# A change to a kernel

A Trainium2 kernel in raw Bass. Each change is traced through the code before it is run; then its result is given, and at the end why.

## The inputs

From the reference program:

~~~python
D_MODEL = 1024
BATCH = 1
SEQ = 512
DEPTH = 2
N_MIXERS = 4
D_FF = 2816
NORM_EPS = 1e-6
N_SUBLAYERS = 3
N_ADA = 3 * N_SUBLAYERS
POOL_WINDOWS = (2, 4, 8, 16)
POOL_GROUP = D_MODEL // len(POOL_WINDOWS)
POOL_MAX_W = max(POOL_WINDOWS)
FOX_HEADS = 16
FOX_HEAD_DIM = D_MODEL // FOX_HEADS
FOX_BLOCK = 128
S5_GROUP = 16
S5_GROUPS = D_MODEL // S5_GROUP
S5_STATE = 64
S5_DT_MIN = 1e-3
S5_DT_MAX = 1e-1
CONV_WIDTH = 3
LAYERS_PER_MIXER = tuple(len(range(m, DEPTH, N_MIXERS)) for m in range(N_MIXERS))
HEAD_DIM = 64
A_HEADS = 8
B_HEADS = 4
DILATED_CONFIGS = ((128, 1), (512, 4), (2048, 16))
MAX_WINDOW = 2048
Q_BLOCK = 128
A_WIDTH = A_HEADS * HEAD_DIM
B_QK_WIDTH = B_HEADS * 2 * HEAD_DIM
B_V_WIDTH = B_HEADS * 2 * HEAD_DIM
ATTN_IN = 3 * A_WIDTH + 2 * B_QK_WIDTH + B_V_WIDTH
ATTN_OUT = A_WIDTH + B_V_WIDTH
ATTN_SPLITS = (A_WIDTH, 2 * A_WIDTH, 3 * A_WIDTH, 3 * A_WIDTH + B_QK_WIDTH, 3 * A_WIDTH + 2 * B_QK_WIDTH)
LRU_WIDTH = D_MODEL
LRU_BLOCKS = 8
def setup_inputs(seed=0):
    out = dict(first_inputs(seed))
    for name, value in second_inputs(seed + 1).items():
        if name != "x":
            out[name + "_2"] = value
    return out
def setup_inputs(seed=0):
    import zlib
    import numpy as np
    out = dict(_drawn_inputs(seed))
    spreads = {}
    factors = {'norm_g': 3.893,
     'pool_scale': 3.228,
     'fox_q_gain': 8.0,
     'fox_k_gain': 8.0,
     'attn_norm_2': 3.626,
     'a_q_norm_2': 32.708,
     'a_k_norm_2': 40.372,
     'b_q_norm_2': 7.292,
     'b_k_norm_2': 7.352,
     'b_sub_norm_2': 157.857,
     'b_lam_q1_2': 32.448,
     'b_lam_k1_2': 200.0,
     'rec_norm_2': 20.439,
     'rec_conv_b_2': 13.783,
     'rec_gate_a_b_2': 58.646,
     'rec_gate_x_b_2': 57.278,
     'ffn_norm_2': 18.45,
     'ffn_conv_b_2': 31.924}
    for name, (base, spread) in spreads.items():
        noise = np.random.default_rng([zlib.crc32(name.encode()), seed]).standard_normal(out[name].shape)
        drawn = base * np.exp(spread * noise) if base else spread * noise
        out[name] = __import__('jax').numpy.asarray(drawn.astype(out[name].dtype))
    for name, factor in factors.items():
        out[name] = (out[name] * factor).astype(out[name].dtype)
    return out
~~~

## The kernel

This version passes the check below. Parts that the changes do not touch are left out, as marked.

~~~python
from contextlib import ExitStack
import numpy as np
import concourse.bass as bass
from concourse import mybir
F32, F32R, BF16, I32 = mybir.dt.float32, mybir.dt.float32r, mybir.dt.bfloat16, mybir.dt.int32
ALU = mybir.AluOpType
ACT = mybir.ActivationFunctionType
S, D, KT = 512, 1024, 8
DFF, FFN2 = 2816, 3072
NSUB = 6
ADA = 3 * D
EPS = 1e-6
RING = 4
HEADS, HD = 16, 64
MASKED = -1e30
RSQRT_SEED = float(0x5F3759DF)
SEG = [0, 128, 384, 768, 1280]
QORDER = (0, 2, 1, 3)
SUM_SLOT, LAST_SLOT = 3, 2
PIECE = 768
NPIECE = ADA // PIECE
LOG1P = [1 / 3, 1 / 5, 1 / 7, 1 / 9, 1 / 11, 1 / 13, 1 / 15]
_COLS = [("c", KT), ("adab", NSUB * 24), ("ng", NSUB * KT), ("pscale", KT), ("attn_norm", KT), ("rec_norm", KT),
# ... lines 24 to 26 left out
COL, NCOL = {}, 0
# ... lines 28 to 53 left out
        st = dict(f, kind=kind, **at)
        plan.append(st)
        add = dict(c=0, g=0, n=0, x=0, e=0, cv=0, q=0, a=0, o=0)
# ... lines 57 to 82 left out
    for st, after in zip(plan, plan[1:] + [None]):
        st["next"] = after if after is not None and after["kind"] == "norm" else None
    return plan, at["c"]
def chunks_to(nt, t):
    return ((t + 1) * nt + 7) // 8
def build(nc, A, out, upto=None):
    plan, NCH = make_plan(upto)
    ctx = ExitStack()
    with ctx:
        def sb(name, shape, dt=F32, at=None):
            return (at or ctx).enter_context(nc.sbuf_tensor(name, shape, dt))
        def sem(name):
            return ctx.enter_context(nc.semaphore(name))
        raw = sb("raw", [128, RING, 1024])
        wh = sb("wh", [128, RING, 1024], F32R)
        wl = sb("wl", [128, RING, 1024], F32R)
        X = sb("X", [128, KT, S])
        HH = sb("HH", [128, KT, S], F32R)
        HL = sb("HL", [128, KT, S], F32R)
        with ExitStack() as hidden:
            AH = sb("AH", [128, 12, S], F32R, hidden)
            AL = sb("AL", [128, 12, S], F32R, hidden)
        arena = sb("arena", [128, 12 * 1024])
        acc = sb("acc", [128, 2, ADA])
        piece = sb("piece", [128, 2, PIECE])
        with ExitStack() as temps:
            WK = sb("WK", [128, 4, S], F32, temps)
            SG = sb("SG", [128, 2, S], F32, temps)
            PR = sb("PR", [128, 2, S], F32, temps)
            HT = sb("HT", [128, 2, S], F32, temps)
            PADS = sb("PADS", [128, 2, S + 16], F32, temps)
            sb("spare", [128, 224], F32, temps)
        SP_ = sb("SP_", [128, 2, 1280])
        PTS = sb("PTS", [128, 10, 128])
        TB = sb("TB", [128, 2, 1280])
# ... lines 118 to 125 left out
        cond = sb("cond", [128, KT])
        st4 = sb("st4", [128, 6, 4])
        sp4 = sb("sp4", [128, 8, KT])
        lam = sb("lam", [128, 8])
        gains = sb("gains", [128, 8])
        NM = sb("NM", [128, 2, 4])
        Z = sb("Z", [128, 4, 4])
        rz = sb("rz", [128, 2, 4])
        QB = arena[:, 0:4096].rearrange("p (k t) -> p k t", k=KT)
        KB = arena[:, 4096:8192].rearrange("p (k t) -> p k t", k=KT)
        VB = arena[:, 8192:12288].rearrange("p (k c) -> p k c", k=4)
        XIN = QB.rearrange("p k t -> p (k t)").rearrange("p (a c) -> p a c", a=4)
        ADA0 = arena[:, 4096:12288].rearrange("p (a c) -> p a c", a=4)
        OT = acc[:, 0, 0:1024].rearrange("p (s q w) -> p s q w", s=2, q=4)
        OTMP = acc[:, 0, 1024:1536].rearrange("p (q w) -> p q w", q=4)
        acc_tiles = acc[:, :, :].rearrange("p a c -> p (a c)").rearrange("p (k t) -> p k t", k=12)
        spare_tiles = piece[:, :, :].rearrange("p a c -> p (a c)").rearrange("p (k t) -> p k t", k=3)
        def lru_r(t):
            o = (4096 if t < 4 else 10240) + 512 * (t % 4)
            return arena[:, o:o + 512]
        def lru_i(t):
            return acc_tiles[:, t, :]
        def lru_t(t):
            return (SG if t % 4 < 2 else PR)[:, t % 2, :]
        def lru_a(t):
            return spare_tiles[:, t % 2, :]
        lru_x = spare_tiles[:, 2, :]
        def gelu_at(i):
            return acc_tiles[:, 8:12, :] if i == 0 else WK[:, :, :]
        PS = [ctx.enter_context(nc.psum_tensor(f"PS{i}", [128, 4, 512], F32)) for i in range(2)]
        def attend_bank(b, g):
            return PS[(g + b // 4) % 2][:, b % 4, :]
        negcum = nc.dram_tensor("negcum", (HEADS, S), F32, kind="Internal").ap()
        raw_full = [sem(f"raw_full{r}") for r in range(RING)]
        hi_done, lo_done, chunk_used, bank_free = sem("hi_done"), sem("lo_done"), sem("chunk_used"), sem("bank_free")
        par_in, x_in, const_done = sem("par_in"), sem("x_in"), sem("const_done")
        ada0_in = [sem(f"ada0_in{i}") for i in range(4)]
        piece_in = [sem("piece_in0"), sem("piece_in1")]
        cond_done, ada0_step, ada_ready, ada_sum, gate_read, pool_step = (sem("cond_done"), sem("ada0_step"), sem("ada_ready"),
                                                               sem("ada_sum"), sem("gate_read"), sem("pool_step"))
        xt_done, x_ready, sq_ready, sq_added, sq_used, root_ready, rb_ready = (sem("xt_done"), sem("x_ready"), sem("sq_ready"), sem("sq_added"),
                                                                     sem("sq_used"), sem("root_ready"), sem("rb_ready"))
        ht_done, hh_done, h_ready, vec_step, act_step = (sem("ht_done"), sem("hh_done"), sem("h_ready"),
                                                         sem("vec_step"), sem("act_step"))
# ... lines 170 to 189 left out
        def P(name, i=0, n=1):
            c = COL[name] + i
            return par[:, c:c + n]
        def attn_scales(fox):
            return [0, 0, 1, 1] if fox else [2, 3, 4, 5]
        def qk_dst(fox, i):
            if fox:
                return (QB if i < 2 else KB)[:, 4 * (i % 2):4 * (i % 2) + 4, :]
            return (QB if i % 2 == 0 else KB)[:, 4 * (i // 2):4 * (i // 2) + 4, :]
        block = ctx.enter_context(nc.Block())
        @block.sync
        def _(sp):
            sp.dma_start(par[:, :], A["params"]).then_inc(par_in, 16)
            sp.dma_start(ident[:, :], A["ident"]).then_inc(par_in, 16)
            sp.dma_start(maskf[:, :], A["mask"]).then_inc(par_in, 16)
            sp.dma_start(bones[:, :], A["bones"]).then_inc(par_in, 16)
            sp.dma_start(XIN, A["x"].rearrange("b (a p) c -> p (b a) c", p=128)).then_inc(x_in, 16)
            for k in range(KT):
                if k >= 4:
                    sp.wait_ge(ada0_step, k - 3)
                sp.dma_start(ADA0[:, k % 4, :], A["ada_w"][0, k * 128:(k + 1) * 128, 0:2 * D]).then_inc(ada0_in[k % 4], 16)
            def load(c, slot):
                sp.dma_start(raw[:, slot, :], A["stream"][c, :, :]).then_inc(raw_full[slot], 16)
            for c in range(min(RING, NCH)):
                load(c, c)
            rounds = NCH // RING
            if rounds > 1:
                with sp.Fori(1, rounds) as i:
                    for r in range(RING):
                        sp.wait_ge(lo_done, i * RING + (r + 1 - RING))
                        load(i * RING + r, r)
            for c in range(max(rounds, 1) * RING, NCH):
                sp.wait_ge(lo_done, c + 1 - RING)
                load(c, c % RING)
            for a in range(4):
                sp.wait_ge(out_rows, a + 1)
                sp.dma_start(out[0, a * 128:(a + 1) * 128, :], XIN[:, a, :]).then_inc(out_done, 16)
            sp.wait_ge(out_done, 64)
        @block.gpsimd
        def _(pl):
            pl.memset(ones[:, :], 1.0).then_inc(const_done, 1)
            pl.wait_ge(par_in, 64)
            pl.wait_ge(cond_done, 1)
            nsub = sum(1 for st in plan if st["kind"] == "norm" and st["s"] is not None)
            pieces = [(0, k, 2 * D + q * 512, 512) for k in range(KT) for q in range(2)]
            pieces += [(s, k, q * PIECE, PIECE) for s in range(1, nsub) for k in range(KT) for q in range(NPIECE)]
            def load_piece(m):
                if m >= 2:
                    pl.wait_ge(pool_step, 2 * (m - 1))
                s, k, c, n = pieces[m]
                layer, sub = s // 3, s % 3
                pl.dma_start(piece[:, m % 2, 0:n], A["ada_w"][layer, k * 128:(k + 1) * 128, sub * ADA + c:sub * ADA + c + n])\
                    .then_inc(piece_in[m % 2], 16)
            for m in range(2):
                load_piece(m)
            for m, (s, k, c, n) in enumerate(pieces):
                if k == 0 and c == 0 and s >= 2:
                    pl.wait_ge(ada_sum, 2 * (s - 1))
                w, a = piece[:, m % 2, 0:n], acc[:, s % 2, c:c + n]
                pl.wait_ge(piece_in[m % 2], 16 * (m // 2 + 1))
                pl.tensor_tensor(w, w, cond[:, k:k + 1].broadcast_to((128, n)), ALU.mult).then_inc(pool_step, 1)
                pl.wait_ge(pool_step, 2 * m + 1)
                if k == 0:
                    pl.tensor_copy(a, w).then_inc(pool_step, 1)
                else:
                    pl.tensor_tensor(a, a, w, ALU.add).then_inc(pool_step, 1)
                if k == KT - 1 and c + n == ADA:
                    pl.wait_ge(pool_step, 2 * m + 2)
                    pl.sem_inc(ada_ready, 1)
                if m + 2 < len(pieces):
                    load_piece(m + 2)
            for st in plan:
                if st["kind"] == "attend":
                    if st["fox"]:
                        pl.wait_ge(cum_done, 1)
                        pl.dma_start(negcum, HT[0:HEADS, 0, :]).then_inc(cum_out, 16)
                        pl.wait_ge(cum_out, 16)
                    for h in range(HEADS):
                        a = st["a"] + h
                        if h >= 2:
                            pl.wait_ge(s_ready, 4 * (a - 1))
                        elif h == 0:
                            pl.wait_ge(qk_done, 2 * (st["q"]))
                        if st["fox"]:
                            pl.dma_start(TB[:, a % 2, 0:S], negcum[h:h + 1, :].broadcast_to((128, S)))\
                                .then_inc(bias_in[a % 2], 16)
                        else:
                            hh = h if h < 8 else 8 + (h - 8) // 2
                            pl.dma_start(TB[:, a % 2, :], A["alibi"][hh, :, :]).then_inc(bias_in[a % 2], 16)
                if st["kind"] == "rec":
                    for t in range(KT):
                        pl.wait_ge(rc_ready, t + 1)
                        if t >= 1:
                            pl.wait_ge(ix_done, 2 * t)
                        pl.tensor_tensor(lru_x, AH[:, t, :].bitcast(F32), AL[:, t, :].bitcast(F32), ALU.add)\
                            .then_inc(ix_done, 1)
                        pl.wait_ge(gates_done, 2 * t + 2)
                        pl.wait_ge(ix_done, 2 * t + 1)
                        pl.tensor_tensor(lru_i(t), lru_i(t), lru_x, ALU.mult).then_inc(ix_done, 1)
        @block.scalar
        def _(act):
            at = dict(split=0)
            F = nc.scalar.activation
            def split(c, dc=0):
                r = c % RING
                act.wait_ge(raw_full[r], dc * 4 + 16 * (c // RING + 1))
                if c >= RING:
                    act.wait_ge(chunk_used, dc + (c + 1 - RING))
                F(wh[:, r, :], raw[:, r, :], ACT.Copy).then_inc(hi_done, 1)
            def split_until(n):
                while at["split"] < min(n, NCH):
                    split(at["split"])
                    at["split"] += 1
            def split_loop(n, dc):
                for c in range(at["split"], at["split"] + n):
                    split(c, dc)
# ... lines 306 to 313 left out
            def square(nm, k):
                n = nm["n"]
                if k % 4 < 3:
                    act.wait_ge(x_ready, nm["x"] - 6 + (k // 4) * 3 + k % 4 + 1)
                else:
                    act.wait_ge(bank_free, nm["g"] - 1 + k // 4)
                if 3 <= k <= 6:
                    act.wait_ge(sq_added, 6 * n + k - 2)
                slot = SUM_SLOT if k == 0 else LAST_SLOT if k == 7 else (k - 1) % 2
                F(WK[:, slot, :], X[:, k, :], ACT.Square).then_inc(sq_ready, 1)
            def tilewise_tail(st, c, nt):
                nm = st["next"]
                for t in range(4):
                    split_until(c + chunks_to(nt, t) + RING - 1)
                    if nm:
                        for k in (range(4) if t == 0 else ()):
                            square(nm, k)
                        square(nm, 4 + t)
                split_until(c + nt // 2 + RING)
            def head_exp(a, i):
                for m, qt in enumerate(QORDER):
                    act.wait_ge(s_ready, 4 * a + m + 1)
                    if m == 0 and i >= 4:
                        act.wait_ge(pv_read, a - 3)
                    seg = SP_[:, a % 2, SEG[qt]:SEG[qt + 1]]
                    F(seg, seg, ACT.Exp, bias=NM[:, a % 2, qt:qt + 1], scale=-1.0,
                      accum_out=Z[:, a % 4, qt:qt + 1]).then_inc(p_ready, 1)
            def hidden_group(st, e, g, c_end, cv, j, dt, it):
# ... lines 342 to 344 left out
                else:
                    for t in range(4):
# ... lines 347 to 349 left out
                        else:
                            w2 = par[:, bass.ds(it * 32 + (col + 2), 1)]
                            b = par[:, bass.ds(it * 32 + (col + 3), 1)]
                        F(WK[:, t, :], PS[g % 2][:, t, :], ACT.Identity, bias=b, scale=w2).then_inc(conv_base, 1)
                    act.wait_ge(bank_free, g + 1 + it * 2)
                    F(SG[:, :, :], WK[:, 0:2, :], ACT.Gelu_apprx_tanh).then_inc(gate_act, 1)
# ... lines 356 to 359 left out
                dst = AH[:, dt:dt + 2, :] if isinstance(dt, int) else AH[:, bass.ds(dt, 2), :]
                F(dst, PR[:, :, :], ACT.Copy).then_inc(act_hi, 1)
            for st in plan:
                kind, c, g = st["kind"], st["c"], st["g"]
                if kind == "norm":
                    n = st["n"]
                    for k in range(KT):
                        if k < 7:
                            act.wait_ge(ht_done, 7 * n + k + 1)
                        else:
                            act.wait_ge(bank_free, g + 1)
                        if st["pool"]:
                            if k >= 2:
                                act.wait_ge(pool_out, k - 1)
                            F(PADS[:, k % 2, 16:16 + S], HT[:, k % 2, :], ACT.Identity,
                              bias=mod[:, st["s"], k:k + 1]).then_inc(pad_done, 1)
                            act.wait_ge(pool_out, k + 1)
                            F(HH[:, k, :], PR[:, k % 2, :], ACT.Copy).then_inc(hh_done, 1)
                        elif st["s"] is not None:
                            F(HH[:, k, :], HT[:, k % 2, :], ACT.Identity,
                              bias=mod[:, st["s"], k:k + 1]).then_inc(hh_done, 1)
                        else:
                            F(HH[:, k, :], HT[:, k % 2, :], ACT.Copy).then_inc(hh_done, 1)
                elif kind == "ffn":
                    e, cv, j = st["e"], st["cv"], 0
# ... lines 385 to 463 left out
                elif kind == "rec":
                    c0, g0 = c, g
                    def rec_base(t):
                        col = COL["recconv"] + t * 5
                        F(WK[:, t % 4, :], PS[(g0 + t // 4) % 2][:, t % 4, :], ACT.Identity, bias=par[:, col + 4:col + 5],
                          scale=par[:, col + 3:col + 4]).then_inc(rc_base, 1)
                    def rec_hi(t):
                        act.wait_ge(rc_conv, t + 1)
                        F(AH[:, t, :], WK[:, t % 4, :], ACT.Copy).then_inc(rc_hi, 1)
# ... lines 473 to 485 left out
                    for h in range(2):
# ... lines 487 to 498 left out
                        for t in tiles:
                            if h == 1:
                                act.wait_ge(y_done, t - 3)
                            F(lru_t(t), lru_r(t), ACT.Tanh, scale=sp4[:, 7, t:t + 1]).then_inc(tanh_done, 1)
                        split_until(cg + 1 + RING + 1)
                        for t in tiles:
                            act.wait_ge(tanh_done, t + 1)
                            F(lru_r(t), lru_r(t), ACT.Exp, scale=sp4[:, 5, t:t + 1]).then_inc(exp_done, 1)
                        for t in tiles:
                            split_until(cg + 1 + RING + 1 + t % 4 // 2)
# ... lines 509 to 512 left out
                        if h == 1:
                            for t in range(4):
                                act.wait_ge(y_done, t + 1)
                                act.wait_ge(y_prod, t + 1)
                                F(HH[:, t, :], gelu_at(0)[:, t, :], ACT.Copy).then_inc(y_hi, 1)
                        F(gelu_at(h), PS[g % 2][:, :, :], ACT.Gelu_apprx_tanh).then_inc(gelu_ready, 1)
                        act.wait_ge(gelu_ready, h + 1)
                        act.sem_inc(bank_free, 1)
                        split_until(cg + 5 + RING)
                        g += 1
                    for t in range(4, KT):
                        act.wait_ge(y_prod, t + 1)
                        F(HH[:, t, :], gelu_at(1)[:, t - 4, :], ACT.Copy).then_inc(y_hi, 1)
                elif kind == "start":
                    for k in range(KT):
                        square(st["next"], k)
                    split_until(RING)
        @block.vector
        def _(dve):
            at = dict(split=0, step=0)
            TT, TS, STT = nc.vector.tensor_tensor, nc.vector.tensor_scalar, nc.vector.scalar_tensor_tensor
            def link(ins):
                at["step"] += 1
                ins.then_inc(vec_step, 1)
                dve.wait_ge(vec_step, at["step"])
            def split(c, dc=0):
                r = c % RING
                dve.wait_ge(hi_done, dc + (c + 1))
                TT(wl[:, r, :], raw[:, r, :], wh[:, r, :].bitcast(F32), ALU.subtract).then_inc(lo_done, 1)
            def split_until(n):
                while at["split"] < min(n, NCH):
                    split(at["split"])
                    at["split"] += 1
            def rsqrt(y, v, t, last=None):
                link(TS(y.bitcast(I32), v.bitcast(I32), -0.5, RSQRT_SEED, ALU.mult, ALU.add))
                for i in range(3):
                    link(TT(t, v, y, ALU.mult))
                    link(STT(t, t, -0.5, y, ALU.mult, ALU.mult))
                    ins = STT(y, t, 1.5, y, ALU.add, ALU.mult)
                    if i == 2 and last is not None:
                        ins.then_inc(last, 1)
                    else:
                        link(ins)
            def log1p_half(w, e, z, p):
                link(TS(z, e, 2.0, None, ALU.add))
                link(nc.vector.reciprocal(z, z))
                link(TT(w, e, z, ALU.mult))
                link(TT(z, w, w, ALU.mult))
                link(TS(p, z, LOG1P[-1], None, ALU.mult))
                for cc in LOG1P[-2::-1]:
                    link(STT(p, p, cc, z, ALU.add, ALU.mult))
                link(STT(w, p, 1.0, w, ALU.add, ALU.mult))
# ... lines 565 to 586 left out
            def add_out(st, g, c_end, first, gate):
                dve.wait_ge(chunk_used, c_end)
                for t in range(4):
                    k = first + t
                    x, p = X[:, k, :], PS[g % 2][:, t, :]
                    if gate is None:
                        ins = TT(x, p, x, ALU.add)
                    else:
                        ins = STT(x, p, gate[:, k:k + 1], x, ALU.mult, ALU.add)
                    ins.then_inc(x_ready if t < 3 else bank_free, 1)
            def add_square(nm, k):
                dve.wait_ge(sq_ready, 8 * nm["n"] + k + 1)
                if k > 1:
                    dve.wait_ge(sq_added, 6 * nm["n"] + k - 1)
                TT(WK[:, SUM_SLOT, :], WK[:, SUM_SLOT, :], WK[:, (k - 1) % 2, :], ALU.add).then_inc(sq_added, 1)
            def modulation(nm, i, g=None):
                s, ps = nm["s"], PS[(nm["g"] if g is None else g) % 2]
                dve.wait_ge(ada_sum, 2 * s + 1 + i)
                if i == 0:
                    link(TT(mod[:, s, 0:16], ps[:, 1, 0:16], P("adab", 24 * s, 16), ALU.add))
                    link(STT(mod[:, s, 8:16], mod[:, s, 8:16], 1.0, P("ng", KT * s, KT), ALU.add, ALU.mult))
                else:
                    gate = mod[:, s, 16:24]
                    half = 1.0 if s % 3 == 1 else 0.5
                    link(TT(gate, ps[:, 1, 16:24], P("adab", 24 * s + 16, 8), ALU.add))
                    link(TS(gate, gate, half, half, ALU.mult, ALU.add))
                    if s == 1:
                        link(TT(gate, gate, P("pscale", 0, KT), ALU.mult))
                if g is not None:
                    dve.sem_inc(gate_read, 1)
            def tilewise_tail(st, c, g, nt, gate):
                nm = st["next"]
                for t in range(4):
# ... lines 620 to 625 left out
                    else:
                        ins = STT(x, p, gate[:, k:k + 1], x, ALU.mult, ALU.add)
                    ins.then_inc(x_ready if t < 3 else bank_free, 1)
                    if nm:
                        if t == 0:
                            for i in (1, 2, 3):
                                add_square(nm, i)
                        elif t == 1 and nm["s"] is not None:
                            modulation(nm, 0)
                        if t < 3:
                            add_square(nm, k)
                split_until(c + nt // 2 + RING)
            def head_scores(a, i, fox, g):
                dve.wait_ge(bias_in[a % 2], 16 * (a // 2 + 1))
                if i >= 2:
                    dve.wait_ge(tr_done, 3 * (a - 1))
                for bk, qts in ((0, (0, 2)), (1, (1,)), (2, (3,))):
                    dve.wait_ge(score_done, 3 * a + bk + 1)
                    for qt in qts:
                        w, o = 128 * (qt + 1), (128 if qt == 2 else 0)
                        bias = TB[:, a % 2, 0:w] if fox else TB[:, a % 2, SEG[qt]:SEG[qt + 1]]
                        nc.vector.tensor_tensor_reduce(
                            SP_[:, a % 2, SEG[qt]:SEG[qt + 1]], attend_bank(bk, g)[:, o:o + w], bias, -1.0, 3e38,
                            ALU.add, ALU.min, NM[:, a % 2, qt:qt + 1]).then_inc(s_ready, 1)
# ... lines 650 to 670 left out
                dst, hi = ((AL[:, dt:dt + 2, :], AH[:, dt:dt + 2, :]) if isinstance(dt, int) else
                           (AL[:, bass.ds(dt, 2), :], AH[:, bass.ds(dt, 2), :]))
                TT(dst, PR[:, :, :], hi.bitcast(F32), ALU.subtract).then_inc(a_ready, 1)
            for st in plan:
                kind, c, g = st["kind"], st["c"], st["g"]
                if kind == "start":
                    for k in range(KT):
                        dve.wait_ge(xt_done, k + 1)
                        nc.vector.tensor_copy(X[:, k, :], PS[k // 4][:, k % 4, :])\
                            .then_inc(x_ready if k % 4 < 3 else bank_free, 1)
                        if 2 <= k:
                            add_square(st["next"], k - 1)
                    dve.wait_ge(cond_done, 1)
                    for k in range(KT):
                        dve.wait_ge(ada0_in[k % 4], 16 * (k // 4 + 1))
                        if k == 0:
                            TS(acc[:, 0, 0:2 * D], ADA0[:, 0, :], cond[:, 0:1], None, ALU.mult).then_inc(ada0_step, 1)
                        else:
                            dve.wait_ge(ada0_step, k)
                            STT(acc[:, 0, 0:2 * D], ADA0[:, k % 4, :], cond[:, k:k + 1], acc[:, 0, 0:2 * D], ALU.mult, ALU.add)\
                                .then_inc(ada0_step, 1)
                    split_until(RING)
                elif kind == "norm":
                    n, s, ps = st["n"], st["s"], PS[g % 2]
                    if s == 0:
                        modulation(st, 0)
                    dve.wait_ge(sq_used, n + 1)
                    link(TS(st4[:, 0, :], ps[:, 0, 0:4], 1.0 / D, EPS, ALU.mult, ALU.add))
                    rsqrt(st4[:, 1, :], st4[:, 0, :], st4[:, 2, :], root_ready)
                    dve.wait_ge(rb_ready, n + 1)
                    def finish_tile(k):
                        if st["pool"]:
                            dve.wait_ge(pad_done, k + 1)
                            pad, w = PADS[:, k % 2, :], 2 << (k // 2)
                            bufs = [WK[:, :, :].rearrange("p a b -> p (a b)")[:, i * 528:(i + 1) * 528] for i in range(2)]
                            src, lo, sh, i = pad, 0, 1, 0
                            while sh < w:
                                dst = bufs[i % 2]
                                lo += sh
                                link(TT(dst[:, lo:528], src[:, lo:528], src[:, lo - sh:528 - sh], ALU.add))
                                src, sh, i = dst, sh * 2, i + 1
                            o = PR[:, k % 2, :]
                            if k >= 2:
                                dve.wait_ge(hh_done, 8 * n + k - 1)
                            link(STT(o, src[:, 16:528], 1.0 / w, pad[:, 16:528], ALU.mult, ALU.subtract))
                            link(TT(o[:, 0:w], src[:, 16:16 + w], P("invc", 16 * (k // 2), w), ALU.mult))
                            TT(o[:, 0:w], o[:, 0:w], pad[:, 16:16 + w], ALU.subtract).then_inc(pool_out, 1)
                            dve.wait_ge(hh_done, 8 * n + k + 1)
                            TT(HL[:, k, :], o, HH[:, k, :].bitcast(F32), ALU.subtract).then_inc(h_ready, 1)
                        else:
                            dve.wait_ge(hh_done, 8 * n + k + 1)
                            hh = HH[:, k, :].bitcast(F32)
                            if s is not None:
                                STT(HL[:, k, :], HT[:, k % 2, :], mod[:, s, k:k + 1], hh, ALU.add, ALU.subtract)\
                                    .then_inc(h_ready, 1)
                            else:
                                TT(HL[:, k, :], HT[:, k % 2, :], hh, ALU.subtract).then_inc(h_ready, 1)
                    for k in range(KT):
                        gain = mod[:, s, 8 + k:9 + k] if s is not None else P(st["gain"], st["gcol"] + k)
                        if k >= 2:
                            dve.wait_ge(h_ready, 8 * n + k - 1)
                        STT(HT[:, k % 2, :], X[:, k, :], gain, ps[:, 2, :], ALU.mult, ALU.mult)\
                            .then_inc(ht_done if k < 7 else bank_free, 1)
# ... lines 734 to 823 left out
                elif kind == "attend":
                    a0, fox = st["a"], st["fox"]
                    for i in range(HEADS + 4):
# ... lines 827 to 841 left out
                        if 0 <= h < HEADS:
                            W = 128 if wide else 64
# ... lines 844 to 877 left out
                elif kind == "rec":
                    c0 = c
                    def y_lo(tiles):
                        for t in tiles:
                            dve.wait_ge(y_hi, t + 1)
                            TT(HL[:, t, :], gelu_at(t // 4)[:, t % 4, :], HH[:, t, :].bitcast(F32), ALU.subtract)\
                                .then_inc(o_ready, 1)
                    def rec_tap(t, tap):
                        sh, col = 3 - tap, COL["recconv"] + t * 5 + tap
                        if tap == 2:
                            dve.wait_ge(rc_base, t + 1)
                        else:
                            dve.wait_ge(rc_tap, (4 * (1 - tap) + t + 1) if t < 4 else 2 * t + 1 + (1 - tap))
                        y = WK[:, t % 4, sh:S]
                        STT(y, PS[(g0 + t // 4) % 2][:, t % 4, 0:S - sh], par[:, col:col + 1], y, ALU.mult, ALU.add)\
                            .then_inc(rc_tap if tap else rc_conv, 1)
                    def rec_lo(t):
                        dve.wait_ge(rc_hi, t + 1)
                        TT(AL[:, t, :], WK[:, t % 4, :], AH[:, t, :].bitcast(F32), ALU.subtract).then_inc(rc_ready, 1)
# ... lines 897 to 913 left out
                    for h in range(2):
                        cg = c0 + 8 + 5 * h
                        split_until(cg + 1 + RING)
                        for t in range(4 * h, 4 * h + 5):
                            if t < 4 * h + 4:
                                split_until(cg + 1 + RING + 1 + t % 4 // 2)
                                dve.wait_ge(exp_done, t + 1)
                                if t >= 2:
                                    dve.wait_ge(y_done, t - 1)
                                STT(lru_a(t), lru_r(t), 1.0, lru_t(t), ALU.add, ALU.mult).then_inc(t_read, 1)
                                dve.wait_ge(t_read, t + 1)
                                link(TS(lru_a(t), lru_a(t), -1.0, 1.0, ALU.mult, ALU.add))
# ... lines 926 to 945 left out
                elif kind == "finish":
                    for a in range(4):
                        dve.wait_ge(xt_done, KT + a + 1)
                        nc.vector.tensor_copy(XIN[:, a, :].rearrange("p (b c) -> p b c", b=2),
                                              PS[(g + a // 2) % 2][:, 2 * (a % 2):2 * (a % 2) + 2, :]).then_inc(out_rows, 1)
        @block.tensor
        def _(pe):
            MM = nc.tensor.matmul
            def unit(c, half, g, operands, first, last, dc=0, swap=False, width=4):
                r = c % RING
                if half == 0:
                    pe.wait_ge(lo_done, dc + (c + 1))
                for j in range(width):
                    o = PS[g % 2][:, j, :]
                    xh, xl = operands(j)
                    if swap:
                        w = slice(512 * half, 512 * half + 512)
                        trio = ((xh, wh[:, r, w]), (xh, wl[:, r, w]), (xl, wh[:, r, w]))
                    else:
                        w = slice(512 * half + 128 * j, 512 * half + 128 * j + 128)
                        trio = ((wh[:, r, w], xh), (wh[:, r, w], xl), (wl[:, r, w], xh))
                    for i, (l, x) in enumerate(trio):
                        mm = MM(o, l, x, start=(first and i == 0), stop=(last and i == 2))
                if half == 1:
                    mm.then_inc(chunk_used, 1)
            def group(c, g, n, tiles, ready=None, inserts=None, dc=0, dg=0, swap=False):
                if g >= 2:
                    pe.wait_ge(bank_free, dg + (g - 1))
                for k in range(n):
                    if ready:
                        for s_, v in ready(k):
                            pe.wait_ge(s_, v)
                    unit(c + k // 2, k % 2, g, lambda j: tiles(k, j), k == 0, k == n - 1, dc, swap)
                    if inserts and k in inserts:
                        inserts[k]()
            def ada_sums(nm, i0, i1, g=None):
                s = nm["s"]
                if s == 0 and i0 == 0:
                    pe.wait_ge(ada0_step, KT)
                else:
                    pe.wait_ge(ada_ready, s + 1)
                for i in range(i0, i1):
                    mm = MM(PS[(nm["g"] if g is None else g) % 2][:, 1, i:i + 1], acc[:, s % 2, 128 * i:128 * i + 128], ones[:, 0:1],
                            start=True, stop=True)
                if i1 in (16, 24):
                    mm.then_inc(ada_sum, 1)
            def square_sums(nm, slot):
                if slot == SUM_SLOT:
                    pe.wait_ge(sq_added, 6 * nm["n"] + 6)
                else:
                    pe.wait_ge(sq_ready, 8 * nm["n"] + 8)
                for a in range(4):
                    mm = MM(PS[nm["g"] % 2][:, 0, a:a + 1], WK[:, slot, 128 * a:128 * a + 128], ones[:, 0:1],
                            start=(slot == SUM_SLOT and a == 0), stop=(slot == LAST_SLOT), skip_group_check=True)
                if slot == LAST_SLOT:
                    mm.then_inc(sq_used, 1)
            def tilewise(st, c, g, nt, operand):
                nm = st["next"]
# ... lines 1004 to 1022 left out
            def head_mms(h, fox, g):
                p0 = 64 * (h % 2)
                qs, ks = QB[p0:p0 + 64, h // 2, :], KB[p0:p0 + 64, h // 2, :]
                for bk, qts in ((0, (0, 2)), (1, (1,)), (2, (3,))):
                    for qt in qts:
# ... lines 1028 to 1031 left out
                        if fox:
                            mm = MM(dst[:, o + w - 128:o + w], identb[:, :], maskb[:, :],
                                    start=False, stop=True, skip_group_check=True)
                    mm.then_inc(score_done, 1)
            def h_tile(k, j):
                return HH[:, k, :], HL[:, k, :]
            def a_tile(k, j):
                return AH[:, k, :], AL[:, k, :]
            pe.wait_ge(par_in, 64)
            pe.wait_ge(const_done, 3)
            for st in plan:
                kind, c, g, n = st["kind"], st["c"], st["g"], st["n"]
                h_ready_at = lambda k: [(h_ready, 8 * n - 8 + k + 1)]
                if kind == "start":
                    pe.wait_ge(x_in, 16)
                    for k in range(KT):
                        for a in range(4):
                            mm = nc.tensor.transpose(PS[k // 4][:, k % 4, 128 * a:128 * a + 128],
                                                     XIN[:, a, 128 * k:128 * k + 128], ident[:, :])
                        mm.then_inc(xt_done, 1)
                elif kind == "norm":
                    ps, s = PS[g % 2], st["s"]
                    if s == 0:
                        pe.wait_ge(bank_free, g - 1)
                        ada_sums(st, 0, 16)
                        square_sums(st, SUM_SLOT)
                    if s:
                        ada_sums(st, 16, 20)
                    square_sums(st, LAST_SLOT)
                    if s:
                        ada_sums(st, 20, 24)
                    pe.wait_ge(root_ready, n + 1)
                    for a in range(4):
                        mm = MM(ps[:, 2, 128 * a:128 * a + 128], st4[:, 1, a:a + 1].broadcast_to((128, 128)), ident[:, :],
                                start=True, stop=True)
                    mm.then_inc(rb_ready, 1)
                elif kind == "ffn":
                    e = st["e"]
                    c_last = c + sum(4 * ng + nt for ng, nt in st["halves"])
                    for ng, nt in st["halves"]:
                        pairs = ng // 2
                        with pe.Fori(0, pairs) as it:
                            for u in range(2):
# ... lines 1075 to 1091 left out
                elif kind == "poolmix":
                    group(c, g, 2, lambda k, j: (HH[:, 2 * (j // 2) + k, :], HL[:, 2 * (j // 2) + k, :]),
                          lambda k: [(h_ready, 8 * n - 8 + 3 + k)])
                    pe.wait_ge(h_ready, 8 * n)
                    tilewise(st, c + 1, g + 1, 2,
                             lambda j, k: (HH[:, 4 + 2 * (j // 2) + k, :], HL[:, 4 + 2 * (j // 2) + k, :]))
                elif kind == "attproj":
                    q, pend = st["q"], []
                    def stat(gq, t, idx):
                        def go():
                            pe.wait_ge(qk_square, idx + 1)
                            MM(PS[gq % 2][:, t, :], bones[:, :], WK[:, t, :], start=True, stop=True).then_inc(qk_stat, 1)
                        return go
# ... lines 1105 to 1125 left out
                                def first_scores(fox=st["fox"], g=g, q=st["q"]):
                                    pe.wait_ge(bank_free, g)
                                    pe.wait_ge(qk_done, 2 * q + 8)
                                    head_mms(0, fox, g + 1)
# ... lines 1130 to 1134 left out
                elif kind == "attend":
# ... lines 1136 to 1138 left out
                    for i in range(HEADS + 3):
# ... lines 1140 to 1143 left out
                        if 2 <= i <= HEADS + 1:
                            b, h = a - 2, i - 2
                            wide = not fox and h >= 8
                            W = 128 if wide else 64
# ... lines 1148 to 1184 left out
                        def ready(k):
                            if k == KT - 1:
                                return [(bank_free, ga + 1)]
                            return [(o_ready, st["o"] - (KT - 1) + k + 1)]
                    else:
                        def ready(k):
                            return [(o_ready, st["o"] - KT + k + 1)]
# ... lines 1192 to 1214 left out
def _pack(inp):
    f = {k: np.asarray(v) for k, v in inp.items()}
    units = []
    def rows(w, k):
        return w[128 * k:128 * k + 128]
    def dense(w, cols):
        for c in cols:
            for k in range(w.shape[0] // 128):
                units.append(rows(w, k)[:, c:c + 512])
    def tilewise(w, c):
        nk = w.shape[0] // 128
        blocks = [rows(w, k)[:, c + 128 * j:c + 128 * j + 128] for j in range(4) for k in range(nk)]
        for i in range(0, len(blocks), 4):
            units.append(np.concatenate(blocks[i:i + 4], 1))
    def project(w):
        dense(w, (0,))
        tilewise(w, 512)
    def ffn(w_in, w_out, halves):
        width, g0, k0 = w_in.shape[1] // 2, 0, 0
        for ng, nt in halves:
# ... lines 1235 to 1267 left out
    for half in range(2):
# ... lines 1269 to 1278 left out
    def put(name, a):
        a = np.asarray(a)
        par[:a.shape[0], COL[name]:COL[name] + a.shape[1]] = a
    def cols(v):
        return np.asarray(v).reshape(-1, 128).T
# ... lines 1284 to 1290 left out
    for n_, k_ in (("fq", "fox_q_gain"), ("fk", "fox_k_gain"), ("aq", "a_q_norm_2"), ("ak", "a_k_norm_2"),
                   ("bq", "b_q_norm_2"), ("bk", "b_k_norm_2")):
        put(n_, cols(np.tile(f[k_][0], 2)))
# ... lines 1294 to 1325 left out
def kernel(**inputs):
# ... lines 1327 to 1333 left out
    A = {n: nc.dram_tensor("in_" + n, a.shape, mybir.dt.from_np(a.dtype), kind="ExternalInput").ap() for n, a in arrays.items()}
    out = nc.dram_tensor("out", (1, S, D), F32, kind="ExternalOutput").ap()
# ... lines 1336 to 1339 left out
~~~

## The check

Each version is built for the chip and then run in the instruction-level simulator with its race detector on. The run must end, and the outputs must be finite and agree with the reference within bounds. A version can fail by a data race, a semaphore race, a deadlock, NaN or inf, wrong values, a read of memory that it has not written, or a refusal by the build. The simulator fills memory that was never written with NaN and refuses most reads of bytes that still belong to an earlier tile.

## Change 1, to the kernel above

~~~diff
--- before.py
+++ after.py
@@ -131,6 +131,7 @@
         NM = sb("NM", [128, 2, 4])
         Z = sb("Z", [128, 4, 4])
         rz = sb("rz", [128, 2, 4])
+        eps_col = sb("eps_col", [128, 1])
         QB = arena[:, 0:4096].rearrange("p (k t) -> p k t", k=KT)
         KB = arena[:, 4096:8192].rearrange("p (k t) -> p k t", k=KT)
         VB = arena[:, 8192:12288].rearrange("p (k c) -> p k c", k=4)
@@ -158,7 +159,8 @@
         negcum = nc.dram_tensor("negcum", (HEADS, S), F32, kind="Internal").ap()
         raw_full = [sem(f"raw_full{r}") for r in range(RING)]
         hi_done, lo_done, chunk_used, bank_free = sem("hi_done"), sem("lo_done"), sem("chunk_used"), sem("bank_free")
-        par_in, x_in, const_done = sem("par_in"), sem("x_in"), sem("const_done")
+        par_in, x_in, const_done, eps_set, seed_ready = (sem("par_in"), sem("x_in"), sem("const_done"), sem("eps_set"),
+                                                         sem("seed_ready"))
         ada0_in = [sem(f"ada0_in{i}") for i in range(4)]
         piece_in = [sem("piece_in0"), sem("piece_in1")]
         cond_done, ada0_step, ada_ready, ada_sum, gate_read, pool_step = (sem("cond_done"), sem("ada0_step"), sem("ada_ready"),
@@ -227,6 +229,7 @@
             sp.wait_ge(out_done, 64)
         @block.gpsimd
         def _(pl):
+            pl.memset(eps_col[:, :], EPS).then_inc(eps_set, 1)
             pl.memset(ones[:, :], 1.0).then_inc(const_done, 1)
             pl.wait_ge(par_in, 64)
             pl.wait_ge(cond_done, 1)
@@ -363,6 +366,10 @@
                 kind, c, g = st["kind"], st["c"], st["g"]
                 if kind == "norm":
                     n = st["n"]
+                    act.wait_ge(sq_used, n + 1)
+                    F(st4[:, 1, :], PS[g % 2][:, 0, 0:4], ACT.Abs_reciprocal_sqrt, bias=eps_col[:, :], scale=1.0 / D)\
+                        .then_inc(seed_ready, 1)
+                    split_until(c + RING)
                     for k in range(KT):
                         if k < 7:
                             act.wait_ge(ht_done, 7 * n + k + 1)
@@ -525,8 +532,11 @@
                         F(HH[:, t, :], gelu_at(1)[:, t - 4, :], ACT.Copy).then_inc(y_hi, 1)
                 elif kind == "start":
                     for k in range(KT):
-                        square(st["next"], k)
-                    split_until(RING)
+                        act.wait_ge(xt_done, k + 1)
+                        F(X[:, k, :], PS[k // 4][:, k % 4, :], ACT.Copy).then_inc(x_ready if k % 4 < 3 else bank_free, 1)
+                        if k:
+                            square(st["next"], k - 1)
+                    square(st["next"], KT - 1)
         @block.vector
         def _(dve):
             at = dict(split=0, step=0)
@@ -634,7 +644,8 @@
                             modulation(nm, 0)
                         if t < 3:
                             add_square(nm, k)
-                split_until(c + nt // 2 + RING)
+                if not nm:
+                    split_until(c + nt // 2 + RING)
             def head_scores(a, i, fox, g):
                 dve.wait_ge(bias_in[a % 2], 16 * (a // 2 + 1))
                 if i >= 2:
@@ -674,29 +685,29 @@
             for st in plan:
                 kind, c, g = st["kind"], st["c"], st["g"]
                 if kind == "start":
-                    for k in range(KT):
-                        dve.wait_ge(xt_done, k + 1)
-                        nc.vector.tensor_copy(X[:, k, :], PS[k // 4][:, k % 4, :])\
-                            .then_inc(x_ready if k % 4 < 3 else bank_free, 1)
-                        if 2 <= k:
-                            add_square(st["next"], k - 1)
+                    for k in range(1, KT - 1):
+                        add_square(st["next"], k)
                     dve.wait_ge(cond_done, 1)
-                    for k in range(KT):
-                        dve.wait_ge(ada0_in[k % 4], 16 * (k // 4 + 1))
-                        if k == 0:
-                            TS(acc[:, 0, 0:2 * D], ADA0[:, 0, :], cond[:, 0:1], None, ALU.mult).then_inc(ada0_step, 1)
-                        else:
-                            dve.wait_ge(ada0_step, k)
-                            STT(acc[:, 0, 0:2 * D], ADA0[:, k % 4, :], cond[:, k:k + 1], acc[:, 0, 0:2 * D], ALU.mult, ALU.add)\
-                                .then_inc(ada0_step, 1)
-                    split_until(RING)
                 elif kind == "norm":
                     n, s, ps = st["n"], st["s"], PS[g % 2]
-                    if s == 0:
-                        modulation(st, 0)
                     dve.wait_ge(sq_used, n + 1)
                     link(TS(st4[:, 0, :], ps[:, 0, 0:4], 1.0 / D, EPS, ALU.mult, ALU.add))
-                    rsqrt(st4[:, 1, :], st4[:, 0, :], st4[:, 2, :], root_ready)
+                    y, t_ = st4[:, 1, :], st4[:, 2, :]
+                    dve.wait_ge(seed_ready, n + 1)
+                    link(TT(t_, st4[:, 0, :], y, ALU.mult))
+                    link(STT(t_, t_, -0.5, y, ALU.mult, ALU.mult))
+                    STT(y, t_, 1.5, y, ALU.add, ALU.mult).then_inc(root_ready, 1)
+                    if s == 0:
+                        for k in range(KT):
+                            dve.wait_ge(ada0_in[k % 4], 16 * (k // 4 + 1))
+                            if k == 0:
+                                TS(acc[:, 0, 0:2 * D], ADA0[:, 0, :], cond[:, 0:1], None, ALU.mult).then_inc(ada0_step, 1)
+                            else:
+                                dve.wait_ge(ada0_step, k)
+                                STT(acc[:, 0, 0:2 * D], ADA0[:, k % 4, :], cond[:, k:k + 1], acc[:, 0, 0:2 * D],
+                                    ALU.mult, ALU.add).then_inc(ada0_step, 1)
+                        modulation(st, 0)
+                    split_until(st["c"] + RING)
                     dve.wait_ge(rb_ready, n + 1)
                     def finish_tile(k):
                         if st["pool"]:
@@ -951,31 +962,43 @@
         @block.tensor
         def _(pe):
             MM = nc.tensor.matmul
-            def unit(c, half, g, operands, first, last, dc=0, swap=False, width=4):
+            def unit(c, half, g, operands, first, last, dc=0, swap=False, lo_after=None):
                 r = c % RING
                 if half == 0:
                     pe.wait_ge(lo_done, dc + (c + 1))
-                for j in range(width):
-                    o = PS[g % 2][:, j, :]
-                    xh, xl = operands(j)
-                    if swap:
-                        w = slice(512 * half, 512 * half + 512)
-                        trio = ((xh, wh[:, r, w]), (xh, wl[:, r, w]), (xl, wh[:, r, w]))
-                    else:
-                        w = slice(512 * half + 128 * j, 512 * half + 128 * j + 128)
-                        trio = ((wh[:, r, w], xh), (wh[:, r, w], xl), (wl[:, r, w], xh))
-                    for i, (l, x) in enumerate(trio):
-                        mm = MM(o, l, x, start=(first and i == 0), stop=(last and i == 2))
+                def weights(part, j):
+                    return part[:, r, 512 * half + 128 * j:512 * half + 128 * j + 128]
+                if lo_after:
+                    for j in range(4):
+                        MM(PS[g % 2][:, j, :], weights(wh, j), operands(j)[0], start=first, stop=False)
+                        MM(PS[g % 2][:, j, :], weights(wl, j), operands(j)[0], start=False, stop=False)
+                    pe.wait_ge(*lo_after)
+                    for j in range(4):
+                        mm = MM(PS[g % 2][:, j, :], weights(wh, j), operands(j)[1], start=False, stop=last)
+                else:
+                    for j in range(4):
+                        xh, xl = operands(j)
+                        if swap:
+                            w = slice(512 * half, 512 * half + 512)
+                            trio = ((xh, wh[:, r, w]), (xh, wl[:, r, w]), (xl, wh[:, r, w]))
+                        else:
+                            trio = ((weights(wh, j), xh), (weights(wh, j), xl), (weights(wl, j), xh))
+                        for i, (l, x) in enumerate(trio):
+                            mm = MM(PS[g % 2][:, j, :], l, x, start=(first and i == 0), stop=(last and i == 2))
                 if half == 1:
                     mm.then_inc(chunk_used, 1)
             def group(c, g, n, tiles, ready=None, inserts=None, dc=0, dg=0, swap=False):
                 if g >= 2:
                     pe.wait_ge(bank_free, dg + (g - 1))
                 for k in range(n):
-                    if ready:
-                        for s_, v in ready(k):
+                    lo_after = None
+                    for s_, v in (ready(k) if ready else ()):
+                        if k == 0 and s_ is h_ready and not swap:
+                            lo_after = (s_, v)
+                            pe.wait_ge(hh_done, v)
+                        else:
                             pe.wait_ge(s_, v)
-                    unit(c + k // 2, k % 2, g, lambda j: tiles(k, j), k == 0, k == n - 1, dc, swap)
+                    unit(c + k // 2, k % 2, g, lambda j: tiles(k, j), k == 0, k == n - 1, dc, swap, lo_after)
                     if inserts and k in inserts:
                         inserts[k]()
             def ada_sums(nm, i0, i1, g=None):
@@ -1052,8 +1075,7 @@
                 elif kind == "norm":
                     ps, s = PS[g % 2], st["s"]
                     if s == 0:
-                        pe.wait_ge(bank_free, g - 1)
-                        ada_sums(st, 0, 16)
+                        pe.wait_ge(bank_free, g)
                         square_sums(st, SUM_SLOT)
                     if s:
                         ada_sums(st, 16, 20)
@@ -1065,6 +1087,8 @@
                         mm = MM(ps[:, 2, 128 * a:128 * a + 128], st4[:, 1, a:a + 1].broadcast_to((128, 128)), ident[:, :],
                                 start=True, stop=True)
                     mm.then_inc(rb_ready, 1)
+                    if s == 0:
+                        ada_sums(st, 0, 16)
                 elif kind == "ffn":
                     e = st["e"]
                     c_last = c + sum(4 * ng + nt for ng, nt in st["halves"])
~~~

### Trace

1. The diff, hunk by hunk.
 - A new SBUF buffer `eps_col` of shape [128, 1].
 - New semaphores `eps_set` and `seed_ready`.
 - GpSimd memsets `eps_col` and increments `eps_set`, ahead of the `ones` memset.
 - ScalarE, norm: reads bank 0 of `PS[g % 2]` and `eps_col`, writes `st4[:, 1, :]`, then splits to `c + RING`.
 - ScalarE, start: copies X out of PSUM, with the squares one tile behind. Its splits are removed.
 - VectorE, tail: the final split runs only when no norm follows.
 - VectorE, start: the X copies and the ADA0 loop leave.
 - VectorE, norm: one refinement replaces `rsqrt`. The ADA0 loop, `modulation` and a split follow.
 - PE `unit` and `group`: `width` goes. `lo_after` delays the HL matmuls of k = 0.
 - PE, norm 0: waits `bank_free` for g, and `ada_sums` moves behind the broadcast.

2. Start, with k by hand. ACT waits `xt_done >= k + 1`, copies `PS[k // 4][:, k % 4, :]`, and raises `x_ready` six times and `bank_free` twice. The norm's own last increment must be matched by `bank_free, g + 1`, so g = 2 there. Square 0 waits `x_ready >= 1`. Square 3 waits `bank_free >= 1`, and it is issued after copy 4. Square 6 waits `x_ready >= 6`, and square 7 waits `bank_free >= 2`. ACT's own copies reach every one of these values before the square that needs it.

3. Can the WK slots be overwritten early? Square 3 reuses slot 0 and waits `sq_added >= 1`, raised by `add_square(1)`, which itself waits `sq_ready >= 2`. Square 6 waits `sq_added >= 4`. VectorE runs k = 1 to 6 and gives six additions, the number `square_sums` waits for. This order closes.

4. Does VectorE still see X after losing its copies? Its first X read is the HT product, behind `rb_ready`. That follows `root_ready`, `sq_used` and `sq_ready >= 8`, and each square waited on its X tile. `dve.wait_ge(rb_ready, n + 1)` closes it. The PE's wait `bank_free >= 2` is met by ACT copy 7, after `PS[0]` has been fully read.

5. Is there a cycle in norm 0? PE sums the squares, ACT seeds, VectorE refines and raises `root_ready`, and PE broadcasts and waits `ada0_step >= 8`. VectorE's loop needs only `cond_done` (its producer is left out) and `ada0_in`. SP loads k = 4 after step 1 and k = 7 after step 4, then issues the raw chunks. ACT's split 0 waits for raw, while VectorE does not need ACT until `hi_done`. `modulation(st, 0)` waits `ada_sum >= 1`, raised by the moved PE call. All the waits can be met.

6. Splits in later norms: ACT's tail already reaches `c + nt // 2 + RING`. VectorE reaches the same chunk at `split_until(st["c"] + RING)`. The inner splits of the tail are left out. The postponed chunks are not needed by the PE's square sums or broadcast.

7. `lo_after`: for h_ready at k = 0 the PE waits `hh_done` at the same count, since both semaphores rise eight times per norm. The wh·HH and wl·HH products follow, then the wait on `h_ready`, then wh·HL. For poolmix v is 8n − 8 + 3, which covers tiles 0 and 2. `start=first` falls only on the first product of each j, and each j has its own bank. The last mm increments only when half is 1. Whether a left-out caller passes `width` cannot be told.

8. Operands of the new activation: a PSUM fp32 source, an SBUF fp32 destination, a [128, 1] bias and an immediate scale. ScalarE may read PSUM. `st4[:, 1, :]` was last read by the previous norm's broadcast, which precedes this norm's `sq_used` on the PE. The refinement computes y·(1.5 − 0.5·v·y²) with the right sign: t = v·y, then −0.5·t·y, then (t + 1.5)·y. VectorE waits `seed_ready, n + 1` before reading y. Values look right if the seed is reasonable.

9. Who orders `eps_col`? The writer is `pl.memset(eps_col[:, :], EPS).then_inc(eps_set, 1)`. The name `eps_set` is new, so every use would be in the diff, and no engine waits for it. There is an indirect path: the later `ones` memset raises `const_done`, PE waits for 3, and `sq_used` follows. That path rests on the earlier memset having finished when the later one signals. The Trainium skill's GPSIMD Engine Reference says consecutive Pool instructions are no barrier between the cores, though each core starts N+1 only after its share of N. A completed `ones` would then imply a completed `eps_col`, but no engine waits for `eps_set`, the semaphore that this write itself raises. The access is possibly unordered to a race detector.

10. Who orders the two readers of bank 0? ACT: `act.wait_ge(sq_used, n + 1)`, then a read of `PS[g % 2][:, 0, 0:4]`. VectorE: `dve.wait_ge(sq_used, n + 1)`, then `TS(st4[:, 0, :], ps[:, 0, 0:4], ...)`. For n = 0 both are released by the same increment from the last square sum. `seed_ready` is waited for only after the VectorE read, and ACT waits for nothing VectorE raises after that read. All 128 partitions are touched, so every quadrant is shared.

11. Do two reads matter? The Trainium skill's PSUM page says ScalarE and VectorE on one bank and quadrant at once raise `PSUM_COLLISION`, reads against reads included, and can return wrong data. The reads are short, but they start from the same event, and this recurs in every norm. Printed code elsewhere, such as `rec_tap` at tap 2, orders its first VectorE read behind ACT's with `rc_base`. No line does so here.

12. Remaining: `eps_col` adds 4 bytes of data per partition, and the total cannot be formed. PE writes of modulation sums go to bank 1, away from this pair. `mod` is read by ACT as a bias after `ht_done`, which VectorE raises after the linked modulation.

13. Weighing: the unordered shared read of bank 0 occurs at the first norm on every schedule. The unwaited `eps_set` stands beside it, and both belong to the same class. No deadlock or value fault was found. The forecast is a data race at the first norm, with doubt only over whether the checker counts two reads, or trusts GpSimd's completion order.

Verdict before the run: it fails with a data race (chance of passing: 30 in 100).

### Result

The version failed with a data race.

~~~text
PsumBankConflict: PSUM bank conflict (core 0): Activation READ(PS0) and the earlier DVE READ(PS0) both use PSUM bank 0, partitions 0-31, and nothing orders them: the earlier instruction is DVE instruction #39 and engine Activation is only synchronized with DVE instructions through #38.
Prior Instruction I-4720 : DVE TensorScalarPtr wait:S[sq_used]>=1 out=[dt.float32@st4_set:[[24, 128], [1, 4]]] in=[dt.float32@PS0_set:[[2048, 128], [1, 4]], 0.0009765625, 0.000001] op0=AluOpType.mult reverse0=False op1=AluOpType.add reverse1=False apply_transpose=False is_tensor_scalar_addr=False is_scalar_tensor_tensor=False is_tensor_tensor_scan=False negate_second_output=False  update:S[vec_step]++1
Current Instruction I-1364 : ACT Activation wait:S[sq_used]>=1 out=[dt.float32@st4_set+4:[[24, 128], [1, 4]]] in=[dt.float32@PS0_set:[[2048, 128], [1, 4]], dt.float32@eps_col_set:[[1, 128], [1, 1]], 0.0009765625, 0] func=ActivationFunctionType.Abs_reciprocal_sqrt  update:S[seed_ready]++1
~~~

## Trying a fix

Step 10 found this fault: Activation I-1364 and DVE I-4720 share `sq_used` >= 1 and read PS0 bank 0; Activation knows DVE only through #38, not #39. The repair makes VectorE wait `seed_ready` before its read, and makes ScalarE wait `eps_set`, which step 9 found unwaited.

~~~diff
--- before.py
+++ after.py
@@ -367,4 +367,5 @@
                 if kind == "norm":
                     n = st["n"]
+                    act.wait_ge(eps_set, 1)
                     act.wait_ge(sq_used, n + 1)
                     F(st4[:, 1, :], PS[g % 2][:, 0, 0:4], ACT.Abs_reciprocal_sqrt, bias=eps_col[:, :], scale=1.0 / D)\
@@ -692,7 +693,7 @@
                     n, s, ps = st["n"], st["s"], PS[g % 2]
                     dve.wait_ge(sq_used, n + 1)
+                    dve.wait_ge(seed_ready, n + 1)
                     link(TS(st4[:, 0, :], ps[:, 0, 0:4], 1.0 / D, EPS, ALU.mult, ALU.add))
                     y, t_ = st4[:, 1, :], st4[:, 2, :]
-                    dve.wait_ge(seed_ready, n + 1)
                     link(TT(t_, st4[:, 0, :], y, ALU.mult))
                     link(STT(t_, t_, -0.5, y, ALU.mult, ALU.mult))
~~~

`seed_ready` rises once per norm, after ScalarE's bank read, so the VectorE read at count n + 1 follows it. ScalarE waits for nothing that VectorE raises after that point before the seed, so no cycle appears. `eps_set` rises once at the start of GpSimd and orders the bias. Remaining doubts are the left-out callers of `unit`, the unprinted tail splits, and the accuracy of one refinement; none looks likely to fail. Chance of passing: 77 in 100.

The patched version passed the check.

The run confirms that the two readers of bank 0 are now ordered in every norm; the patched version was not run on a chip. The `seed_ready` wait cures the fault and gives up only the overlap of ScalarE's seed with VectorE's scale-and-add. The opposite order, ScalarE waiting for VectorE's read, is another place to mend. The `eps_set` wait had no run of its own, so its need is not proven.

## Why change 1 failed

The rule that decides the case is in the Trainium skill's PSUM page: two engines on one bank and quadrant need an order, even if both only read. In the kernel before the change, VectorE was the only reader of the sums in bank 0, and PE's `sq_used` was enough for it.

A chip would be exposed as well: the page reports `PSUM_COLLISION` and mostly wrong data for ScalarE and VectorE reads that meet. Whether these two short reads would overlap is not run.

The trace in hindsight. Step 10 decided it, by noting that `seed_ready` is awaited too late, and step 11 gave the rule for two reads; both hold. The result settles the doubt in step 13 over whether the checker counts two reads: it does.

The runs do not settle step 9's doubt about `eps_set`: the failing message names only the bank, and the patched version adds the wait on `eps_set` together with the other edit.

Step 5 left the producer of `cond_done` open, step 6 the tail's inner splits, and step 7 any caller passing `width`, all on left-out lines; the patched version leaves these as they were and passes. Step 8 assumed a reasonable seed; the patched version uses the same function with one refinement and stays within the bounds in the simulator.

To carry over. When a change lets a second engine read or write a PSUM bank and quadrant that another engine also uses, check that one access is ordered after the other is complete. A shared wait on the PE's increment orders each reader behind the writer but not the readers against each other.
